# A change to a kernel

A Trainium2 kernel in raw Bass. Each change is traced through the code before it is run; then its result is given, and at the end why.

## The inputs

From the reference program:

~~~python
D_MODEL = 1024
BATCH = 1
SEQ = 256
DEPTH = 2
N_MIXERS = 2
DIFF_HEAD_DIM = 64
DIFF_HEADS = D_MODEL // (2 * DIFF_HEAD_DIM)
MOBA_HEAD_DIM = 64
MOBA_HEADS = D_MODEL // MOBA_HEAD_DIM
MOBA_BLOCK = 256
MOBA_TOPK = 3
Q_BLOCK = 128
MOBA_Q_CHUNK = 16
D_FF = 2816
N_EXPERTS = 8
TOP_K_EXPERTS = 2
D_EXPERT = 3584
NORM_EPS = 1e-6
SUBLN_EPS = 1e-5
N_DIFF_LAYERS = (DEPTH + 1) // 2
N_MOBA_LAYERS = DEPTH // 2
kernel_name = 'hybrid_diffattn_moba_moe_trunk'
_drawn_inputs = setup_inputs
def setup_inputs(seed: int = 0) -> dict:
    key = jax.random.key(seed)
    ks = jax.random.split(key, 18)
    D = D_MODEL
    nrm = jax.random.normal
    return {
        'x': nrm(ks[0], (BATCH, SEQ, D), jnp.float32),
        'norm_mix': 1.0 + 0.02 * nrm(ks[1], (DEPTH, D), jnp.float32),
        'norm_ffn': 1.0 + 0.02 * nrm(ks[2], (DEPTH, D), jnp.float32),
        'diff_w_qkv': nrm(ks[3], (N_DIFF_LAYERS, D, 3 * D), jnp.float32) * D ** -0.5,
        'diff_w_o': nrm(ks[4], (N_DIFF_LAYERS, D, D), jnp.float32) * D ** -0.5,
        'diff_lambda': 0.1 * nrm(ks[5], (N_DIFF_LAYERS, 4, DIFF_HEAD_DIM), jnp.float32),
        'diff_subln': 1.0 + 0.02 * nrm(ks[6], (N_DIFF_LAYERS, 2 * DIFF_HEAD_DIM), jnp.float32),
        'moba_w_qkv': nrm(ks[7], (N_MOBA_LAYERS, D, 3 * D), jnp.float32) * D ** -0.5,
        'moba_w_o': nrm(ks[8], (N_MOBA_LAYERS, D, D), jnp.float32) * D ** -0.5,
        'ffn_w_gate': nrm(ks[9], (N_DIFF_LAYERS, D, D_FF), jnp.float32) * D ** -0.5,
        'ffn_w_up': nrm(ks[10], (N_DIFF_LAYERS, D, D_FF), jnp.float32) * D ** -0.5,
        'ffn_w_down': nrm(ks[11], (N_DIFF_LAYERS, D_FF, D), jnp.float32) * D_FF ** -0.5,
        'moe_router': nrm(ks[12], (N_MOBA_LAYERS, D, N_EXPERTS), jnp.float32) * D ** -0.5,
        'moe_w_gate': nrm(ks[13], (N_MOBA_LAYERS, N_EXPERTS, D, D_EXPERT), jnp.float32) * D ** -0.5,
        'moe_w_up': nrm(ks[14], (N_MOBA_LAYERS, N_EXPERTS, D, D_EXPERT), jnp.float32) * D ** -0.5,
        'moe_w_down': nrm(ks[15], (N_MOBA_LAYERS, N_EXPERTS, D_EXPERT, D), jnp.float32) * D_EXPERT ** -0.5,
        'final_norm': 1.0 + 0.02 * nrm(ks[16], (D,), jnp.float32),
    }
def setup_inputs(seed=0):
    import zlib
    import numpy as np
    out = dict(_drawn_inputs(seed))
    spreads = {}
    factors = {}
    for name, (base, spread) in spreads.items():
        noise = np.random.default_rng([zlib.crc32(name.encode()), seed]).standard_normal(out[name].shape)
        drawn = base * np.exp(spread * noise) if base else spread * noise
        out[name] = __import__('jax').numpy.asarray(drawn.astype(out[name].dtype))
    for name, factor in factors.items():
        out[name] = (out[name] * factor).astype(out[name].dtype)
    return out
~~~

## The kernel

This version passes the check below. Parts that the changes do not touch are left out, as marked.

~~~python
import math
from contextlib import ExitStack
import numpy as np
import concourse.bass as bass
from concourse import mybir
F32 = mybir.dt.float32
F32R = mybir.dt.float32r
I32 = mybir.dt.int32
U32 = mybir.dt.uint32
ALU = mybir.AluOpType
ACT = mybir.ActivationFunctionType
AX = mybir.AxisListType
P = 128
GROUP = 512
RING = 7
# ... lines 16 to 18 left out
GS = 8
SLOT = GS * GROUP
BIG = 1e30
def trunk(nc, x, norm_mix, norm_ffn, diff_w_qkv, diff_w_o, diff_lambda, diff_subln, moba_w_qkv, moba_w_o,
          ffn_w_gate, ffn_w_up, ffn_w_down, moe_router, moe_w_gate, moe_w_up, moe_w_down, final_norm, out):
    _, T, D = x.shape
    TB = T // P
    KD = D // P
    FF = ffn_w_gate.shape[2]
    E, DE = moe_w_gate.shape[1], moe_w_gate.shape[3]
    W = 512
    NF = -(-FF // W)
    NE = DE // W
    FBW = W // P
    PAIRS = D // P
    UNITS = PAIRS * TB
    EPS, SUB_EPS, SUB = 1e-6, 1e-5, 1.0 - (0.8 - 0.6 * math.exp(0.0))
# ... lines 36 to 43 left out
    def rows(w, r, n):
        return w[0][r:r + n, :].rearrange("(g p) n -> p g n", p=P)
    QKV = [("qk", 0), ("v", 0), ("qk", 1), ("qk", 2), ("v", 1), ("qk", 3)]
# ... lines 47 to 51 left out
        for kind, j in QKV:
# ... lines 53 to 94 left out
    for c in range(1, NE, 2):
        item_slots += [(kind, c, 2, part) for kind in ("gate", "up") for part in range(2)]
        item_slots += [("down", d, 1, 0) for d in range(max(c - 2, 0), c)]
    item_slots += [("down", d, 1, 0) for d in range(NE - 2, NE)]
    item_slot = {key: j for j, key in enumerate(item_slots)}
    PAIRED = [(0, 1)] + [(c, 2) for c in range(1, NE, 2)]
    IS = len(item_slots)
    AHEAD_SLOTS = 2
    SHIFT = IS - AHEAD_SLOTS
    assert NE % 2
    IG = GS * IS
    KINDS = "sbsbsbs"
    LAST = len(KINDS)
    FEW = P // 2
    BIG_AT = [i for i in range(LAST) if KINDS[i] == "b"]
# ... lines 110 to 115 stand in the diff
    UP_END = {item_slot["up", c, wide, wide - 1]: (c, wide) for c, wide in PAIRED}
    TURN_AFTER = {item_slot["gate", 1, 2, 0]: [0], item_slot["down", 0, 1, 0]: [1, 2]}
    TURN_AFTER.update({item_slot["down", c - 2, 1, 0]: [c] for c in range(3, NE)})
    SCATTER_AT = {item_slot["gate", 3, 2, 0]: (0, 2), item_slot["gate", 5, 2, 0]: (2, 4)}
    assert LAST == E - 1 and FEW_AT[0] == 0 and len(FEW_AT) == 5
    assert IS % RING == 0 and IG % HL == 0 and all(g == GS for _, g in slots[-RING:])
    assert NG % 4 == 0 and all(g % 4 == 0 for _, g in slots)
    with ExitStack() as ctx:
        def sb(name, shape, dt=F32, stack=ctx):
            return stack.enter_context(nc.sbuf_tensor(name, shape, dt))
        def sem(name):
            return ctx.enter_context(nc.semaphore(name))
# ... lines 128 to 134 left out
        ahead = [sb("ahead0", [P, SLOT], F32, early)]
# ... lines 136 to 149 left out
        resT = sb("resT", [P, KD, T])
        rowbuf = sb("rowbuf", [P, TB, D])
        rt = sb("rt", [P, KD, E])
        ident = sb("ident", [P, P])
        ones = sb("ones", [P, P])
        before = sb("before", [P, P])
# ... lines 156 to 159 left out
        ssq = sb("ssq", [P, 2, TB])
        rstd = sb("rstd", [P, 2, TB])
# ... lines 162 to 179 left out
        val = sb("val", [P, TB, D], F32, attn)
        probs = sb("probs", [P, 2, 2, T], F32, attn)
        lam = probs[:, 0, 0, :].rearrange("p (a d) -> p a d", a=4)
        lam_prod = probs[:, 0, 1, 0:64]
        junk = sb("junk", [P, P], F32, attn)
        probsT = sb("probsT", [P, 2, 4, P], F32, attn)
        dist = sb("dist", [P, 3 * P], F32, attn)
# ... lines 187 to 195 stand in the diff
        ihi = sb("ihi", [P, KD, P], F32R)
        ilo = sb("ilo", [P, KD, P], F32R)
        few_in = resT[:, KD - 2:KD, :].rearrange("p c (k t) -> p (c k) t", t=FEW)
        diagonals = sb("diagonals", [P, 2, 2, TB, P])
        spare = diagonals[:, :, :, :, :].rearrange("p w a b n -> p (w a b n)")
        few_rows_of = spare[:, 0:W]
        spread = spare[:, W:W + T]
        squares_of = sb("squares_of", [P, D])
        few_hid = squares_of[:, :].rearrange("p (c k t) -> p c k t", k=FBW, t=P)
# ... lines 205 to 250 left out
        psA = ctx.enter_context(nc.psum_tensor("psA", [P, 2, W], F32))
        psB = ctx.enter_context(nc.psum_tensor("psB", [P, 2, W], F32))
        psY = ctx.enter_context(nc.psum_tensor("psY", [P, 4, W], F32))
        x_in = [sem(f"x_in{tb}") for tb in range(TB)]
        head_in = [sem(f"head_in{j}") for j in range(3)]
        gains_in = sem("gains_in")
        lam_in = sem("lam_in")
# ... lines 258 to 263 stand in the diff
        group_used = sem("group_used")
        ident_set = sem("ident_set")
        consts = sem("consts")
        scales_set = sem("scales_set")
        gains_T = sem("gains_T")
        gains_set = sem("gains_set")
        lam_exp = sem("lam_exp")
        lam_dot = sem("lam_dot")
        ssq_done = sem("ssq_done")
# ... lines 273 to 298 left out
        resT_set = sem("resT_set")
# ... lines 300 to 326 left out
        ihi_done = sem("ihi_done")
# ... lines 328 to 335 left out
        few_rows_set = sem("few_rows_set")
        diagonals_set = sem("diagonals_set")
# ... lines 338 to 344 left out
        scatter_mm = sem("scatter_mm")
        add_done = sem("add_done")
        m_silu = sem("m_silu")
        m_hid = sem("m_hid")
# ... lines 349 to 351 left out
        out_gained = sem("out_gained")
        out_first = sem("out_first")
        out_rows = sem("out_rows")
        stored = sem("stored")
# ... lines 356 to 404 left out
        def out_row(tb):
            return blocks(resT, tb * KD // TB, KD // TB)
# ... lines 407 to 411 left out
        def ring_at(i, j):
            if not isinstance(i, int) or i:
                return (NS + SHIFT + j) % RING
            return (NS + (j if j < RING else j - AHEAD_SLOTS)) % RING
        def slot_landed(i, j):
            r = ring_at(i, j)
            last = max(s for s in range(NS) if s % RING == r)
            if isinstance(i, int) and i == 0:
                return full_at[last] + 16 * ((j if j < RING else j - AHEAD_SLOTS) // RING + 1)
            in_first = sum(1 for n in range(SHIFT) if (NS + n) % RING == r)
            return (i - 1) * (16 * IS // RING) + full_at[last] + 16 * (in_first + j // RING + 1)
# ... lines 423 to 430 left out
        def hi_free(i, m):
            if m < HL:
                return used_at(0, GS * (RING + 1)) if i == BIG_AT[0] else used_at(i - 2, IG + m + 2 - HL)
            return used_at(i, m + 2 - HL)
        def hlo_at(i, c):
            return (i - few_before(i)) * NE + (c + 1)
        def ilo_at(i, k):
            return (i - few_before(i)) * KD + (k + 1)
        def few_at(i):
            return few_before(i) if isinstance(i, int) else i - len(BIG_AT)
        def y_parts(i):
# ... lines 442 to 447 stand in the diff
            return ap.rearrange("q (p g) -> q g p", p=P)
        def in_blocks(ap):
            return ap.rearrange("q (g p) -> q g p", p=P)
        def rows_of(i):
            return FEW if few(i) else P
# ... lines 453 to 457 left out
        PARTS = [(half, tb) for tb in range(TB) for half in range(2)]
        def turned(b, q):
            if b == 0:
                return psY[:, q, :]
# ... lines 462 to 475 left out
        def _(sp):
            for tb in range(TB):
                sp.dma_start(rowbuf[:, tb, :], x[0, tb * P:(tb + 1) * P, :]).then_inc(x_in[tb], 16)
            for s, (src, groups) in enumerate(slots):
                if s == 2:
                    sp.dma_start(lam, diff_lambda[0].partition_broadcast(P)).then_inc(lam_in, 16)
                    sp.dma_start(rt[:, :, :], moe_router[0].rearrange("(k p) e -> p k e", p=P)).then_inc(router_in, 16)
                if s >= RING:
                    sp.wait_ge(group_used, first_group[s - RING + 1])
                dst = ring[s % RING][:, 0:groups * GROUP]
                if s in paired:
                    dst = dst.rearrange("p (k a n) -> p k a n", a=2, n=T)
                    first = 0
                    if s == 0:
                        for j in range(3):
                            ks = slice(2 * j, 2 * j + 2)
                            for a in range(2):
                                sp.dma_start(dst[:, ks, a, :], src[:, ks, a, :]).then_inc(head_in[j], 16)
                        first = 6
                    for a in range(2):
                        sp.dma_start(dst[:, first:, a, :], src[:, first:, a, :]).then_inc(slot_full[s % RING], 16)
                else:
                    dst = dst.rearrange("p (k n) -> p k n", n=src.shape[2])
                    sp.dma_start(dst, src).then_inc(slot_full[s % RING], 16)
            used_past = sp.alloc_register("used_past")
            sp.reg_mov(used_past, NG + GS * (1 - RING))
            def load(i, j, dst, src):
                if is_ahead(i, j):
                    sp.dma_start(dst, src).then_inc(ahead_full[j - RING], 16)
                    return
# ... lines 506 to 511 stand in the diff
                    if first and j == RING:
                        sp.wait_ge(group_used, NG)
                    if first and j == RING + 1:
                        sp.wait_ge(logit_mm, 1)
                    if first and j == 2 * RING + AHEAD_SLOTS:
                        sp.reg_add(used_past, used_past, GS * AHEAD_SLOTS)
                    if kind == "down":
                        src = moe_w_down[0][e, c * W:(c + 1) * W, :]
                        if few(i) and c == 0:
                            src = src.rearrange("(h p g) n -> p h (g n)", p=P, g=2)
                        else:
                            src = src.rearrange("(p g) n -> p (g n)", p=P)
                    else:
                        w, rows = moe_w_gate if kind == "gate" else moe_w_up, D // wide
                        src = w[0][e, part * rows:(part + 1) * rows, c * W:(c + wide) * W].rearrange("(k p) n -> p k n", p=P)
# ... lines 527 to 533 stand in the diff
                e = sp.value_load(extra[0:1, 1 + i:2 + i], min_val=0, max_val=E - 1)
                item(i, e)
            n = n_items(sp)
# ... lines 537 to 547 stand in the diff
            def split_to(n):
                n = min(-(-n // lo_piece(n)) * lo_piece(n), NG)
                while split[0] < n:
                    m, size = split[0], hi_piece(split[0])
                    s, g = group_of[m]
                    if s == 0 and g < 6:
                        act.wait_ge(head_in[g // 2], 32)
                    elif s == 0 or g == 0:
                        act.wait_ge(slot_full[s % RING], full_at[s])
                    if m >= HL:
                        act.wait_ge(group_used, m + size - HL)
                    nc.scalar.copy(hi_of(m, size), part_of(ring, s, g, size)).then_inc(hi_done, size)
                    split[0] += size
            def squares(b, q):
# ... lines 562 to 567 left out
                part = raw_sq[q if b == 0 else min(q, 1)]
                nc.scalar.activation(part, blocks(resT, 2 * q, 2), ACT.Square, scale=D ** -0.5).then_inc(sq_done, 1)
            def normed_hi(b, q):
# ... lines 571 to 574 left out
                for a in range(2):
                    col = GAIN_ROW[NORM_OF[b]] + 2 * q + a
                    ins = nc.scalar.activation(xhi[:, 2 * q + a, :], raw_block(b, q)[:, a * T:(a + 1) * T], ACT.Copy,
                                               scale=gain_cols[:, col:col + 1])
                ins.then_inc(xhi_done, 1)
            def heads_hi(b, first, last):
                for q in range(first, last):
                    bank = turned(b, q)
                    act.wait_ge(turn_done, TURNS[b] + q + 1)
                    if b == 1:
                        ins = nc.scalar.activation(blocks(xhi, 2 * q, 2), bank, ACT.Copy,
                                                   scale=gain_cols[:, 4 * KD:4 * KD + 1])
# ... lines 587 to 589 left out
            def exps(layer, u):
                n = UNITS * layer + u
                keys = (u % TB + 1) * P
                for i in range(2):
                    act.wait_ge(min_done, 2 * n + i + 1)
                    ins = nc.scalar.activation(probs[:, u % 2, i, 0:keys], psY[:, i, 0:keys], ACT.Exp,
                                               scale=-1.0, bias=score_min[:, layer, u, i:i + 1],
                                               accum_out=prob_sum[:, layer, u, i:i + 1])
                ins.then_inc(exp_done, 1)
            def copy_probT(layer, u):
# ... lines 600 to 604 left out
                nc.scalar.copy(probsT[:, u % 2, 0:blocks, :], psY[:, 2, 0:blocks * P]).then_inc(probT_out, 1)
            def head_square(u):
                pair, tb = u // TB, u % TB
                at = tb * 2 + pair % 2
# ... lines 609 to 611 left out
                nc.scalar.activation(junk[:, :], rowbuf[:, tb, pair * P:(pair + 1) * P], ACT.Square,
                                     accum_out=head_ssq[:, pair // 2, at:at + 1]).then_inc(o_ssq, 1)
            def split_qk(layer, j):
# ... lines 615 to 617 left out
                for a, (dst, src) in enumerate(((q_hi, q_raw), (k_hi, k_raw))):
                    act.wait_ge(qk_raw, n + a + 1)
                    nc.scalar.copy(dst[j % 2][:, :, :], src[j % 2][:, :, :]).then_inc(qk_hi, 1)
            def copy_values(layer, idx):
# ... lines 622 to 624 left out
                ps = psA if idx % 2 == 0 else psB
                for tb in range(TB):
                    ins = nc.scalar.activation(val[:, tb, half * W:(half + 1) * W], ps[:, tb, :], ACT.Copy,
                                               scale=rstd_all[:, T + tb:T + tb + 1])
# ... lines 629 to 641 left out
            for layer in range(2):
# ... lines 643 to 653 left out
                for t in range(STEPS):
# ... lines 655 to 676 left out
                    for s in ends[layer][t]:
                        kind, j = QKV[s - s0]
# ... lines 679 to 728 left out
            def gather_hi(i, q):
                act.wait_ge(gather_mm, 2 * i + (q + 1))
                for a in range(4):
                    k, col = 4 * q + a, GAIN_ROW[3] + 4 * q + a
                    if isinstance(i, int) and i == 0:
                        to, at = few_in[:, k, :], first_bank(q)[:, a * P:a * P + FEW]
                    elif few(i):
                        to, at = few_in[:, k, :], slot_bank(1)[:, a * P + q * FEW:a * P + (q + 1) * FEW]
                    else:
                        to, at = ihi[:, k, :], slot_bank(q)[:, a * P:(a + 1) * P]
                    ins = nc.scalar.activation(to, at, ACT.Copy, scale=gain_cols[:, col:col + 1])
                ins.then_inc(ihi_done, 1)
            def gather_few_rows(i):
                if few(i):
                    act.wait_ge(few_rows_mm, few_at(i))
                    nc.scalar.copy(few_rows_of, slot_bank(0)).then_inc(few_rows_set, 1)
            def hidden_hi(i, c):
                act.wait_ge(m_hidT, i * NE + (c + 1))
                nc.scalar.copy(hhi[:, :, place_of(c)], psB[:, half_of(c), :].rearrange("p (b t) -> p b t", t=P)).then_inc(m_hhi, 1)
            def few_hidden(i, n):
                c, wide = PAIRED[n]
                act.wait_ge(m_hidT, i * NE + (c + wide))
# ... lines 751 to 754 left out
            def row_square(half, tb):
# ... lines 756 to 759 left out
                nc.scalar.activation(raw_sq[n % 2], row_bank(half, tb), ACT.Square, scale=D ** -0.5,
                                     accum_out=ssq[:, half, tb:tb + 1]).then_inc(sq_done, 1)
# ... lines 762 to 772 left out
            nc.scalar.copy(logitT[:, :], psA[0:2 * E, 0, 0:T]).then_inc(logitT_out, 1)
            act.wait_ge(rowT_mm, TB)
            nc.scalar.copy(rowbuf[:, :, 0:W], psY[:, 0:TB, :]).then_inc(rows_set, 1)
# ... lines 776 to 781 left out
            nc.scalar.copy(pos[:, 0:TB, :], psA[:, 0, 0:TB * E].rearrange("p (b e) -> p b e", e=E)).then_inc(pos_set, 1)
            for q in range(2):
                gather_hi(0, q)
            def result(i):
                act.wait_ge(group_used, used_at(i, IG))
                if not isinstance(i, int) or i:
                    act.wait_ge(scatter_mm, 4 * i)
                parts = y_parts(i)
                for half, part in enumerate(parts):
                    nc.scalar.copy(part, psY[:, 0 if few(i) else half, :]).then_inc(y_out, 2 // len(parts))
            def few_rows(i):
                first = isinstance(i, int) and i == 0
                if first:
                    act.wait_ge(rs_set, 1)
                for n, (c, wide) in enumerate(PAIRED):
                    if first and n == 3:
                        act.wait_ge(spread_T_mm, 1)
                        nc.scalar.copy(row_and_weight[:, :, :, :].rearrange("p w a t -> p (w a t)"),
                                       psY[:, 2:4, :].rearrange("p b n -> p (b n)")).then_inc(spread_T_set, 1)
# ... lines 801 to 810 stand in the diff
                if not few(i + 1):
                    item_split(i + 1, AHEAD // 2, AHEAD)
            def expert(i):
                done = AHEAD
                for j in range(IS):
                    stop = min(GS * (j + 1) + AHEAD + 2, IG)
# ... lines 817 to 820 left out
                    if j == IS - 3:
                        gather_few_rows(i + 1)
                    if j in GATE_END:
                        act.wait_ge(group_used, used_at(i, GS * (j + 1)))
                        c, wide = GATE_END[j]
                        for d in range(c, c + wide):
                            nc.scalar.activation(in_blocks(hid_of(d)), by_block(psA[:, half_of(d), :]), ACT.Silu).then_inc(m_silu, 1)
                for q in range(2):
                    gather_hi(i + 1, q)
                result(i)
            for i in range(LAST):
                if few(i):
                    few_rows(i)
                else:
                    expert(i)
# ... lines 836 to 852 stand in the diff
            def link(ins):
                links[0] += 1
                ins.then_inc(chain_pool, 1)
                pool.wait_ge(chain_pool, links[0])
            def select(ap, fill, op, base, pattern, per_row):
                return nc.gpsimd.affine_select(out=ap, in_=ap, compare_op=op, fill=fill, base=base,
                                               pattern=pattern, channel_multiplier=per_row)
            nc.gpsimd.memset(halfneg[:, :], -0.5)
            link(nc.gpsimd.memset(ident[:, :], 0.0))
            select(ident[:, :], 1.0, ALU.not_equal, 0, [[-1, P]], 1).then_inc(ident_set, 1)
# ... lines 863 to 881 left out
            nc.gpsimd.tensor_tensor(q_scale[:, 1, :], q_scale[:, 1, :], repeat(second_head[:, 0], 1, PAIRS),
                                    ALU.mult).then_inc(scales_set, 1)
            def root(norm, at):
                pool.wait_ge(norm_eps, norm + 1)
                nc.gpsimd.tensor_tensor(at, at, halfneg[:, 0:TB], ALU.pow).then_inc(norm_set, 1)
            root(0, rstd_all[:, T:T + TB])
            for q in range(4):
                pool.wait_ge(o_ssq, (q + 1) * UNITS // 4)
                at = head_rstd[:, q, :]
                link(nc.gpsimd.tensor_scalar(at, head_ssq[:, q, :], 1.0 / P, SUB_EPS, ALU.mult, ALU.add))
                nc.gpsimd.tensor_tensor(at, at, halfneg[:, 0:2 * TB], ALU.pow).then_inc(o_rstd, 1)
# ... lines 893 to 917 left out
            tt(sum_parts[:, :], ident[0:2 * E, 0:E], ident[0:2 * E, E:2 * E], ALU.add).then_inc(scales_set, 1)
# ... lines 919 to 1000 left out
            pool.wait_ge(group_used, NG)
# ... lines 1002 to 1006 left out
            def pick_rows(i):
                rows = rows_of(i)
# ... lines 1009 to 1022 left out
                tt(pick[:, :, 0:rows], equal[:, 0, :, 0:rows], equal[:, 1, :, 0:rows], ALU.add).then_inc(picks_set, 1)
            def spread_rows(i):
                pool.wait_ge(spread_T_set, 1)
                of = few_slot_at if few(i) else slot_at
                nc.gpsimd.tensor_copy(slot_now[:, :], of[:, i:i + 1] if isinstance(i, int) else of[:, bass.ds(i, 1)]).then_inc(slot_out, 1)
# ... lines 1028 to 1031 left out
                tt(same[:, :, :], same[:, :, :], weights_T, ALU.mult).then_inc(weighed, 1)
                pool.wait_ge(weighed, i + 1)
                if not isinstance(i, int) or i:
                    pool.wait_ge(scatter_mm, 4 * i)
                tt(spread, same[:, 0, :], same[:, 1, :], ALU.add).then_inc(spread_set, 1)
            pick_rows(1)
            for i in range(1, LAST):
                spread_rows(i - 1)
                pick_rows(i + 1)
            n = n_items(pool)
            with pool.Fori(LAST, n) as i:
                spread_rows(i - 1)
                pick_rows(i + 1)
# ... lines 1045 to 1054 stand in the diff
            links = [0]
            def link(ins):
                links[0] += 1
                ins.then_inc(chain_dve, 1)
                dve.wait_ge(chain_dve, links[0])
            halved = [0]
# ... lines 1061 to 1091 left out
            def add_squares(norm, q, part):
# ... lines 1093 to 1095 left out
                nc.vector.tensor_tensor(sq_first, sq_first, part, ALU.add).then_inc(sq_added, 1)
# ... lines 1097 to 1101 left out
            def norm_column(norm):
                dve.wait_ge(norm_mm, norm + 1)
                nc.vector.tensor_scalar(rstd_all[:, T:T + TB], psY[:, 3, T:T + TB], EPS, None, ALU.add).then_inc(norm_eps, 1)
# ... lines 1105 to 1113 left out
            def copy_qk(layer, idx):
                j = QKV[idx][1]
                dve.wait_ge(group_used, first_group[first_slot["qkv", layer] + idx + 1])
                if j >= 2:
                    dve.wait_ge(score_done, UNITS * layer + 4 * (j - 1))
                ps = psA if idx % 2 == 0 else psB
# ... lines 1120 to 1125 left out
                nc.vector.tensor_tensor(k_raw[j % 2][:, :, :], ps[:, 1, :].rearrange("p (a t) -> p a t", t=T),
                                        repeat(rstd_all[:, 0:T], 1, 2), ALU.mult).then_inc(qk_raw, 1)
# ... lines 1128 to 1337 left out
            for tb in range(TB):
                nc.vector.tensor_scalar(pick[:, tb, :].rearrange("p (a n) -> p a n", a=2), repeat(slotno[:, 0:FEW], 1, 2),
                                        psA[:, 0, tb * E:tb * E + 1], f(member[:, tb, 0:1]),
                                        ALU.is_equal, ALU.mult).then_inc(pick_set, 1)
# ... lines 1342 to 1345 left out
            def gather_lo(i, q, bank):
                dve.wait_ge(ihi_done, 2 * i + (q + 1))
                for a in range(4):
                    k, col = 4 * q + a, GAIN_ROW[3] + 4 * q + a
                    nc.vector.scalar_tensor_tensor(
                        out=ilo[:, k, :], in0=bank[:, a * P:(a + 1) * P], scalar=gain_cols[:, col:col + 1],
                        in1=f(ihi[:, k, :]), op0=ALU.mult, op1=ALU.subtract).then_inc(ilo_done, 1)
            def hidden_lo(i, c):
                dve.wait_ge(m_hhi, i * NE + (c + 1))
                nc.vector.tensor_tensor(hlo[:, :, place_of(c)], psB[:, half_of(c), :].rearrange("p (b t) -> p b t", t=P),
                                        f(hhi[:, :, place_of(c)]), ALU.subtract).then_inc(m_hlo, 1)
            def add_rows(i, first, last):
                for part in range(first, last):
                    half, tb = PARTS[part]
                    dve.wait_ge(scatter_mm, 4 * i + (part + 1))
                    r = rowbuf[:, tb, half * W:(half + 1) * W]
                    nc.vector.tensor_tensor(r, slot_bank(half), r, ALU.add).then_inc(add_done, 1)
            dve.wait_ge(norm_mm, 4)
            nc.vector.tensor_copy(rs_of_slot[:, :], psB[:, 1, 0:1]).then_inc(rs_set, 1)
            def few_rows(i):
                for n, (c, wide) in enumerate(PAIRED):
                    dve.wait_ge(m_silu, i * NE + (c + wide))
                    dve.wait_ge(group_used, used_at(i, GS * (item_slot["up", c, wide, wide - 1] + 1)))
                    up_, act_ = by_block(psB[:, 0, 0:wide * FEW_HALF]), in_blocks(few_act(n))
                    if isinstance(i, int) and i == 0:
                        nc.vector.scalar_tensor_tensor(out=act_, in0=up_, scalar=rs_of_slot[:, 0:1], in1=act_,
                                                       op0=ALU.mult, op1=ALU.mult).then_inc(m_hid, wide)
                        continue
                    nc.vector.tensor_tensor(act_, up_, act_, ALU.mult).then_inc(m_hid, wide)
# ... lines 1375 to 1380 left out
            def expert(i):
# ... lines 1382 to 1384 left out
                for j in range(IS):
# ... lines 1386 to 1390 left out
                    if j in UP_END:
                        dve.wait_ge(group_used, used_at(i, GS * (j + 1)))
                        c, wide = UP_END[j]
                        for d in range(c, c + wide):
                            dve.wait_ge(m_silu, i * NE + (d + 1))
                            nc.vector.tensor_tensor(in_blocks(hid_of(d)), by_block(psB[:, half_of(d), :]), in_blocks(hid_of(d)),
                                                    ALU.mult).then_inc(m_hid, 1)
                    if j in SCATTER_AT:
                        add_rows(i - 1, *SCATTER_AT[j])
            for i in range(LAST):
                if few(i):
                    few_rows(i)
                else:
                    expert(i)
# ... lines 1405 to 1422 stand in the diff
            def three(ps, xh, xl, wh, wl, start, stop, shared=False):
                mm(ps, xh, wh, start=start, stop=False, skip_group_check=shared)
                mm(ps, xh, wl, start=False, stop=False, skip_group_check=shared)
                return mm(ps, xl, wh, start=False, stop=stop, skip_group_check=shared)
            def turn_heads(b, first, last):
                for q in range(first, last):
                    if q < 2:
                        pe.wait_ge(v_done, 2 * ATTN.index(b) + 2)
# ... lines 1431 to 1450 left out
            def spread_norm(norm):
                pe.wait_ge(norm_diag, norm + 1)
                mm(psY[:, 3, 0:T], ones[:, :], hidT[:, 3, :], start=True, stop=True).then_inc(spread_mm, 1)
            def cols_group(s, g, b, ps):
# ... lines 1455 to 1461 left out
                ins.then_inc(group_used, 1)
            def turned_group(s, g, b, ps, w=W):
# ... lines 1464 to 1472 left out
                ins.then_inc(group_used, 1)
            def qkv_group(layer, idx, g):
                kind, j = QKV[idx]
                if g == 0 and idx >= 2:
                    last, at = QKV[idx - 2]
                    if last == "v":
                        pe.wait_ge(v_done, 2 * layer + at + 1)
                    else:
                        pe.wait_ge(qk_raw, 2 * (4 * layer + at) + 2)
# ... lines 1482 to 1530 left out
            def turn_probs(layer, u):
# ... lines 1532 to 1538 left out
                at = 0
# ... lines 1540 to 1678 left out
            mm(psB[:, 0, 0:E], count[:, 0, :], member[:, 1, :], start=False, stop=True).then_inc(pos_mm, 1)
# ... lines 1680 to 1687 left out
            def gather_rows(i, q):
                if q == 0:
                    pe.wait_ge(normed_set, 1)
                    pe.wait_ge(picks_set, i)
                    if not isinstance(i, int) or i >= 2:
                        pe.wait_ge(add_done, 4 * (i - 1))
                if few(i):
                    if q == 0:
                        for tb in range(TB):
                            for half in range(2):
                                ins = mm(slot_bank(0)[half * FEW:(half + 1) * FEW, :], pick[:, tb, 0:FEW],
                                         normed[:, tb, half * W:(half + 1) * W], start=tb == 0, stop=tb == TB - 1)
                        ins.then_inc(few_rows_mm, 1)
                    else:
                        pe.wait_ge(few_rows_set, few_at(i))
                        for a in range(4):
                            ins = nc.tensor.transpose(slot_bank(1)[:, a * P:(a + 1) * P], few_rows_of[:, a * P:(a + 1) * P],
                                                      ident[:, :])
                        ins.then_inc(gather_mm, 2)
                else:
                    for tb in range(TB):
                        for k in range(4 * q, 4 * q + 4):
                            ins = mm(slot_bank(q)[:, (k % 4) * P:(k % 4 + 1) * P], normed[:, tb, k * P:(k + 1) * P], pick[:, tb, :],
                                     start=tb == 0 and k % 4 == 0, stop=tb == TB - 1, skip_group_check=True)
                    ins.then_inc(gather_mm, 1)
            def spread_T():
                pe.wait_ge(diagonals_set, 1)
                for what in range(2):
                    for a in range(2):
                        for tb in range(TB):
                            at = (a * TB + tb) * P
                            ins = mm(psY[:, 2 + what, at:at + P], ones[:, :], diagonals[:, what, a, tb, :], start=True, stop=True)
                ins.then_inc(spread_T_mm, 1)
            def scatter(i, first, last):
                pe.wait_ge(y_out, 2 * i + 2)
                pe.wait_ge(spread_set, i + 1)
                if first:
                    pe.wait_ge(add_done, 4 * i + first)
                for half, tb in PARTS[first:last]:
                    cs = slice(tb * P, (tb + 1) * P)
                    if few(i):
                        rows = slice(half * FEW, (half + 1) * FEW)
                        s_, y = spread[rows, cs], y_parts(i)[0][rows, :]
                    else:
                        s_, y = spread[:, cs], y_parts(i)[half]
                    mm(slot_bank(half), s_, y, start=True, stop=True).then_inc(scatter_mm, 1)
            def hidden_turn(i, c):
                pe.wait_ge(m_hid, i * NE + (c + 1))
                for fb in range(FBW):
                    ins = nc.tensor.transpose(psB[:, half_of(c), fb * P:(fb + 1) * P], hid_of(c)[:, fb * P:(fb + 1) * P], ident[:, :])
                ins.then_inc(m_hidT, 1)
            def few_turn(i, n):
                c, wide = PAIRED[n]
                pe.wait_ge(m_hid, i * NE + (c + wide))
                for fb in range(2 * wide):
                    ins = nc.tensor.transpose(psB[:, 1, fb * P:(fb + 1) * P], few_act(n)[:, fb * P:(fb + 1) * P], ident[:, :])
                ins.then_inc(m_hidT, wide)
            def few_products(i, j):
                kind, c, wide, part = item_slots[j]
                raw = ahead[j - RING] if is_ahead(i, j) else ring[ring_at(i, j)]
                if kind == "gate" and c and part == 0:
                    pe.wait_ge(m_silu, i * NE + c)
                if kind == "down" and c == 0 and (not isinstance(i, int) or i):
# ... lines 1751 to 1763 stand in the diff
                    at = raw[:, g * GROUP:(g + 1) * GROUP]
                    if kind == "down":
                        k, half = g // 2, g % 2
                        if c == 0:
                            x = few_hid[:, 0, k % 2, k // 2 * FEW:(k // 2 + 1) * FEW]
                        else:
                            x = few_hid[:, (c + 1) // 2 % 2, k, (c + 1) % 2 * FEW:((c + 1) % 2 + 1) * FEW]
                        ins = mm(psY[half * FEW:(half + 1) * FEW, 0, :], x, at, start=c == 0 and k == 0,
                                 stop=c == NE - 1 and k == FBW - 1)
                    elif wide == 1:
                        ps = psA if kind == "gate" else psB
                        for half in range(2):
                            ins = mm(ps[half * FEW:(half + 1) * FEW, 0, 0:FEW_HALF], few_in[:, g, :],
                                     at[:, half * FEW_HALF:(half + 1) * FEW_HALF], start=g == 0, stop=g == KD - 1)
                    else:
                        ps, k, half = psA if kind == "gate" else psB, part * KD // 2 + g // 2, g % 2
                        ins = mm(ps[half * FEW:(half + 1) * FEW, 0, :], few_in[:, k, :], at, start=k == 0, stop=k == KD - 1)
                    if g % 2:
                        ins.then_inc(group_used, 2)
            def item_slot_products(i, j):
                kind, c, wide, part = item_slots[j]
                if kind == "gate" and c and part == 0:
                    pe.wait_ge(m_silu, i * NE + c)
# ... lines 1787 to 1792 left out
                for g in range(GS):
# ... lines 1794 to 1804 left out
                    else:
# ... lines 1806 to 1808 left out
                        ps = (psA if kind == "gate" else psB)[:, half, :]
                        ins = three(ps, ihi[:, k, :], ilo[:, k, :], wh, wl, k == 0, k == KD - 1)
                    if g % 2:
                        ins.then_inc(group_used, 2)
# ... lines 1813 to 1818 left out
            for tb in range(TB):
                ins = mm(psB[:, 1, 0:1], pick[:, tb, :], rstd[:, 0, tb:tb + 1], start=tb == 0, stop=tb == TB - 1)
            ins.then_inc(norm_mm, 1)
            def expert(i):
                for j in range(IS):
                    if j in SCATTER_AT:
                        scatter(i - 1, *SCATTER_AT[j])
# ... lines 1826 to 1841 stand in the diff
            for i in range(LAST):
                if few(i):
                    few_rows(i)
                else:
                    expert(i)
# ... lines 1847 to 1859 stand in the diff
    import concourse.bacc as bacc
    from concourse.bass_utils import run_bass_kernel_spmd
    nc = bacc.Bacc("TRN2", target_bir_lowering=False, num_devices=1)
    arrays, args = {}, []
    for name in _INS:
        a = np.ascontiguousarray(inputs[name])
        arrays[f"in_{name}"] = a
        args.append(nc.dram_tensor(f"in_{name}", a.shape, mybir.dt.from_np(a.dtype), kind="ExternalInput").ap())
    args.append(nc.dram_tensor("out", inputs["x"].shape, F32, kind="ExternalOutput").ap())
    trunk(nc, *args)
    return run_bass_kernel_spmd(nc, [arrays], core_ids=[0]).results[0]["out"]
~~~

## The check

Each version is built for the chip and then run in the instruction-level simulator with its race detector on. The run must end, and the outputs must be finite and agree with the reference within bounds. A version can fail by a data race, a semaphore race, a deadlock, NaN or inf, wrong values, a read of memory that it has not written, or a refusal by the build. The simulator fills memory that was never written with NaN and refuses most reads of bytes that still belong to an earlier tile. The race detector takes semaphore waits and drains, with what follows from them, as order. Queue order serves between TensorE's matmuls and transposes, except in the row-tile case below; on another engine it does not order a compute instruction's write after an earlier compute instruction's read, whatever the distance. It also counts as data races, when nothing orders them, two engines on one PSUM bank and 32-partition quadrant, reads included; two matmuls from different row tiles of one tiling mode into one bank and quadrant; and two Pool instructions in which different Q7 cores both read or both write the same 16 partitions, the cores being counted from each operand's start partition. A wait on an engine's compute instruction covers its earlier compute instructions. Most reads of SBUF or PSUM bytes last written under another tensor's name are refused, padding included.

## Change 1, to the kernel above

~~~diff
--- before.py
+++ after.py
@@ -110,6 +110,9 @@
     FEW_AT = [i for i in range(E) if i not in BIG_AT]
     FEW_HALF = W // 2
     MAX_ITEMS = E + 5
+    END_GATHER = [item_slot["gate", 5, 2, 0], item_slot["down", 3, 1, 0]]
+    SUM_AT = {item_slot["gate", 5, 2, 1]: (1, 0), item_slot["up", 5, 2, 0]: (0, 1), item_slot["up", 5, 2, 1]: (1, 1),
+              item_slot["down", 4, 1, 0]: (0, 0)}
     BIG_GATHER = [GS * (IS - 2), GS * (IS - 1) + 2]
     FEW_GATHER = [GS * (IS - 3), GS * (IS - 2)]
     GATE_END = {item_slot["gate", c, wide, wide - 1]: (c, wide) for c, wide in PAIRED}
@@ -187,9 +190,9 @@
         rstd_all = sb("rstd_all", [P, T + TB], F32, attn)
         attn.close()
         hidT = sb("hidT", [P, FBW, T])
-        gain = hidT[:, :, :].rearrange("p b n -> p (b n)")
         early = ExitStack()
         ahead.append(sb("ahead1", [P, SLOT], F32, early))
+        gain = ahead[1][:, 0:D]
         early.close()
         hhi = sb("hhi", [P, FBW, T], F32R)
         hlo = sb("hlo", [P, FBW, T], F32R)
@@ -258,6 +261,7 @@
         gain_in = sem("gain_in")
         router_in = sem("router_in")
         slot_full = [sem(f"slot_full{r}") for r in range(RING)]
+        piece_full = [sem(f"piece_full{k}") for k in range(FBW - 1)]
         ahead_full = [sem(f"ahead_full{a}") for a in range(AHEAD_SLOTS)]
         hi_done = sem("hi_done")
         lo_done = sem("lo_done")
@@ -442,6 +446,13 @@
             if few(i):
                 return [blocks(resT, 4, 2)]
             return [out_row(0)[:, half * W:(half + 1) * W] for half in range(2)]
+        def scatters(i):
+            if not isinstance(i, int):
+                return {item_slot[kind, 3, 2, 0]: (2 * a, 2 * a + 2) for a, kind in enumerate(("gate", "up"))}
+            return SCATTER_AT
+        def sum_bank(half, tb):
+            return psY[:, 1 + half, :] if tb else psA[:, half, :]
+        GAINED = [(0, 1), (0, 0), (1, 0), (1, 1)]
         def few_act(n):
             return blocks(hidT, n % 2 * 2, 2)[:, 0:PAIRED[n][1] * FEW_HALF]
         def by_block(ap):
@@ -506,6 +517,12 @@
                 sp.wait_ge(group_used, used_past)
                 sp.dma_start(dst, src).then_inc(slot_full[ring_at(i, j)], 16)
                 sp.reg_add(used_past, used_past, GS)
+            def load_pieces(i, j, dst, src):
+                sp.wait_ge(group_used, used_past)
+                for k in range(FBW):
+                    landed = piece_full[k] if k < FBW - 1 else slot_full[ring_at(i, j)]
+                    sp.dma_start(dst[:, k * D:(k + 1) * D], src[:, k * D:(k + 1) * D]).then_inc(landed, 16)
+                sp.reg_add(used_past, used_past, GS)
             def item(i, e):
                 for j, (kind, c, wide, part) in enumerate(item_slots):
                     first = isinstance(i, int) and i == 0
@@ -527,7 +544,10 @@
                     dst = (ahead[j - RING] if is_ahead(i, j) else ring[ring_at(i, j)])[:, :]
                     if len(src.shape) == 3:
                         dst = dst.rearrange("p (k n) -> p k n", n=src.shape[2])
-                    load(i, j, dst, src)
+                    if j == IS - 1 and not isinstance(i, int):
+                        load_pieces(i, j, dst, src)
+                    else:
+                        load(i, j, dst, src)
             item(0, 0)
             sp.wait_ge(table_set, 1)
             for i in range(1, LAST):
@@ -537,11 +557,11 @@
             with sp.Fori(LAST, n) as i:
                 e = sp.value_load(extra[0:1, bass.ds(i + 1, 1)], min_val=0, max_val=E - 1)
                 item(i, e)
+            sp.dma_start(gain, final_norm.partition_broadcast(P)).then_inc(gain_in, 16)
             for tb in range(TB):
-                sp.wait_ge(out_first, tb + 1)
                 sp.wait_ge(out_rows, tb + 1)
-                sp.dma_start(out[0, tb * P:(tb + 1) * P, :], out_row(tb)).then_inc(stored, 16)
-            sp.wait_ge(stored, 16 * TB)
+                sp.dma_start(out[0, tb * P:(tb + 1) * P, W:D], out_row(tb)[:, W:D]).then_inc(stored, 16)
+            sp.wait_ge(stored, 16 * 2 * TB)
         @block.scalar
         def _(act):
             split = [0]
@@ -801,10 +821,16 @@
                     act.wait_ge(group_used, used_at(i, GS * (item_slot["gate", c, wide, wide - 1] + 1)))
                     nc.scalar.activation(in_blocks(few_act(n)), by_block(psA[:, 0, 0:wide * FEW_HALF]), ACT.Silu,
                                          scale=rs_of_slot[:, 0:1] if first else 1.0).then_inc(m_silu, wide)
+                    if not isinstance(i, int) and n == 3:
+                        for q in range(2):
+                            gather_hi(i + 1, q)
                     few_hidden(i, n)
-                gather_few_rows(i + 1)
-                for q in range(2):
-                    gather_hi(i + 1, q)
+                    if not isinstance(i, int) and n == 2:
+                        gather_few_rows(i + 1)
+                if isinstance(i, int):
+                    gather_few_rows(i + 1)
+                    for q in range(2):
+                        gather_hi(i + 1, q)
                 if not few(i + 1):
                     item_split(i + 1, 0, AHEAD // 2)
                 result(i)
@@ -836,17 +862,19 @@
             n = n_items(act)
             with act.Fori(LAST, n) as i:
                 few_rows(i)
-            act.dma_start(gain, final_norm.partition_broadcast(P)).then_inc(gain_in, 16)
             for part, (half, tb) in enumerate(PARTS):
-                act.wait_ge(add_done, 4 * n + (part - 3))
-                cs = slice(half * W, (half + 1) * W)
-                nc.scalar.activation((spare if tb else squares_of)[:, cs], rowbuf[:, tb, cs], ACT.Square, scale=D ** -0.5,
-                                     accum_out=ssq[:, half, tb:tb + 1]).then_inc(ssq_done, 1)
+                act.wait_ge(scatter_mm, 4 * n + (part - 3))
+                if tb and not half:
+                    act.wait_ge(out_gained, GAINED.index((half, tb)) + 1)
+                nc.scalar.activation((rowbuf[:, 1, :] if tb else squares_of)[:, half * W:(half + 1) * W], sum_bank(half, tb),
+                                     ACT.Square, scale=D ** -0.5, accum_out=ssq[:, half, tb:tb + 1]).then_inc(ssq_done, 1)
             for tb in range(TB):
                 act.wait_ge(rstd_done, tb + 1)
-                act.wait_ge(out_gained, tb + 1)
+                act.wait_ge(out_gained, GAINED.index((0, tb)) + 1)
                 part = out_row(tb)[:, 0:W]
                 nc.scalar.activation(part, part, ACT.Copy, scale=rstd[:, 1, tb:tb + 1]).then_inc(out_first, 1)
+                act.wait_ge(out_first, tb + 1)
+                act.dma_start(out[0, tb * P:(tb + 1) * P, 0:W], part).then_inc(stored, 16)
         @block.gpsimd
         def _(pool):
             links = [0]
@@ -1045,10 +1073,8 @@
             spread_rows(n - 1)
             for tb in range(TB):
                 at = rstd[:, 1, tb:tb + 1]
-                pool.wait_ge(ssq_done, 2 * tb + 1)
-                link(nc.gpsimd.tensor_scalar(at, ssq[:, 0, tb:tb + 1], EPS, None, ALU.add))
                 pool.wait_ge(ssq_done, 2 * tb + 2)
-                link(tt(at, at, ssq[:, 1, tb:tb + 1], ALU.add))
+                link(nc.gpsimd.tensor_scalar(at, ssq[:, 0, tb:tb + 1], ssq[:, 1, tb:tb + 1], EPS, ALU.add, ALU.add))
                 tt(at, at, halfneg[:, 0:1], ALU.pow).then_inc(rstd_done, 1)
         @block.vector
         def _(dve):
@@ -1405,18 +1431,18 @@
             n = n_items(dve)
             with dve.Fori(LAST, n) as i:
                 few_rows(i)
-            for part, (half, tb) in enumerate(PARTS):
-                dve.wait_ge(scatter_mm, 4 * n + (part - 3))
-                ps, r = psA[:, half, :] if tb else psY[:, 2 + half, :], rowbuf[:, tb, half * W:(half + 1) * W]
-                nc.vector.tensor_tensor(r, ps, r, ALU.add).then_inc(add_done, 1)
             dve.wait_ge(gain_in, 16)
-            dve.wait_ge(add_done, 4 * n)
-            for tb in range(TB):
-                nc.vector.tensor_tensor(out_row(tb)[:, 0:W], rowbuf[:, tb, 0:W], gain[:, 0:W], ALU.mult).then_inc(out_gained, 1)
+            for half, tb in GAINED:
+                dve.wait_ge(scatter_mm, 4 * n + (PARTS.index((1, tb)) - 3))
+                if (half, tb) != GAINED[0]:
+                    dve.wait_ge(ssq_done, PARTS.index((half, tb)) + 1)
+                cs = slice(half * W, (half + 1) * W)
+                nc.vector.tensor_tensor(out_row(tb)[:, cs], sum_bank(half, tb), gain[:, cs], ALU.mult).then_inc(out_gained, 1)
             for tb in range(TB):
                 dve.wait_ge(rstd_done, tb + 1)
-                nc.vector.scalar_tensor_tensor(out=out_row(tb)[:, W:D], in0=rowbuf[:, tb, W:D], scalar=rstd[:, 1, tb:tb + 1],
-                                               in1=gain[:, W:D], op0=ALU.mult, op1=ALU.mult).then_inc(out_rows, 1)
+                dve.wait_ge(out_gained, GAINED.index((1, tb)) + 1)
+                part = out_row(tb)[:, W:D]
+                nc.vector.tensor_scalar(part, part, rstd[:, 1, tb:tb + 1], None, ALU.mult).then_inc(out_rows, 1)
         @block.tensor
         def _(pe):
             mm = nc.tensor.matmul
@@ -1751,13 +1777,19 @@
                     pe.wait_ge(y_out, 2 * i)
                 if kind == "down":
                     pe.wait_ge(m_hhi, i * NE + (c + 1))
+                pieces = j == IS - 1 and not isinstance(i, int)
                 if is_ahead(i, j):
                     pe.wait_ge(ahead_full[j - RING], 16)
-                else:
+                elif not pieces:
                     pe.wait_ge(slot_full[ring_at(i, j)], slot_landed(i, j))
                 for g in range(GS):
                     m = GS * j + g
-                    if m in FEW_GATHER:
+                    if pieces and g % 2 == 0:
+                        if g // 2 < FBW - 1:
+                            pe.wait_ge(piece_full[g // 2], 16 * (i - (LAST - 1)))
+                        else:
+                            pe.wait_ge(slot_full[ring_at(i, j)], slot_landed(i, j))
+                    if isinstance(i, int) and m in FEW_GATHER:
                         gather_rows(i + 1, FEW_GATHER.index(m))
                     if j == 0 and g % 4 == 0:
                         pe.wait_ge(ihi_done, 2 * i + g // 4 + 1)
@@ -1826,16 +1858,28 @@
                     item_slot_products(i, j)
                     for c in TURN_AFTER.get(j, []):
                         hidden_turn(i, c)
+            def start_sum(i, half, tb):
+                pe.wait_ge(add_done, 4 * i)
+                if half and tb:
+                    pe.wait_ge(few_rows_set, few_at(i + 1))
+                elif not half and not tb:
+                    pe.wait_ge(m_hid, i * NE + NE)
+                mm(sum_bank(half, tb), ident[:, :], rowbuf[:, tb, half * W:(half + 1) * W], start=True, stop=False,
+                   skip_group_check=True)
             def few_rows(i):
                 turns = {item_slot["gate", 1, 2, 0]: 0}
                 for n in range(1, len(PAIRED)):
                     turns[item_slot["down", max(PAIRED[n][0] - 2, 0), 1, 0]] = n
                 for j in range(IS):
-                    if j in SCATTER_AT:
+                    if j in scatters(i):
                         if not isinstance(i, int) or i:
-                            scatter(i - 1, *SCATTER_AT[j])
+                            scatter(i - 1, *scatters(i)[j])
                         elif SCATTER_AT[j][0]:
                             spread_T()
+                    if not isinstance(i, int) and j in END_GATHER:
+                        gather_rows(i + 1, END_GATHER.index(j))
+                    if not isinstance(i, int) and j in SUM_AT:
+                        start_sum(i, *SUM_AT[j])
                     few_products(i, j)
                     if j in turns:
                         few_turn(i, turns[j])
@@ -1847,13 +1891,12 @@
             n = n_items(pe)
             with pe.Fori(LAST, n) as i:
                 few_rows(i)
-            pe.wait_ge(ihi_done, 2 * n + 2)
             pe.wait_ge(spread_set, n)
             pe.wait_ge(y_out, 2 * n)
             for half, tb in PARTS:
-                ps, rows = (psA if tb else psY[:, 2:4, :])[:, half, :], slice(half * FEW, (half + 1) * FEW)
-                mm(ps, spread[rows, tb * P:(tb + 1) * P], y_parts(n - 1)[0][rows, :], start=True,
-                   stop=True).then_inc(scatter_mm, 1)
+                rows = slice(half * FEW, (half + 1) * FEW)
+                mm(sum_bank(half, tb), spread[rows, tb * P:(tb + 1) * P], y_parts(n - 1)[0][rows, :], start=False, stop=True,
+                   skip_group_check=True).then_inc(scatter_mm, 1)
 _INS = ["x", "norm_mix", "norm_ffn", "diff_w_qkv", "diff_w_o", "diff_lambda", "diff_subln", "moba_w_qkv", "moba_w_o",
         "ffn_w_gate", "ffn_w_up", "ffn_w_down", "moe_router", "moe_w_gate", "moe_w_up", "moe_w_down", "final_norm"]
 def kernel(**inputs):
~~~

### Trace

1. The hunks, in order.
 - Constants: `END_GATHER`, `SUM_AT` (item slots).
 - `gain` moves from `hidT` to `ahead[1][:, 0:D]`.
 - Three `piece_full` semaphores.
 - `scatters`, `sum_bank` (psA 0/1, psY 1/2), `GAINED`.
 - SP: `load_pieces` for the last slot of a loop item; gain DMA after the loop; stores of columns W:D only.
 - ACT few_rows: in loop items the next gather's copies move earlier. ACT tail: squares from PSUM, stores of columns 0:W.
 - Pool: one `tensor_scalar` with a pointer scalar and EPS.
 - DVE tail: gained products straight from PSUM.
 - PE: piece waits, moved gathers and scatters, `start_sum`, accumulating final products without the `ihi_done` wait.

2. Slot numbers. NE = 7. With gate 0 and up 0 in front (those lines are left out), the slots are 0 g0, 1 u0, 2-3 g1, 4-5 u1, 6 d0, 7-8 g3, 9-10 u3, 11 d1, 12 d2, 13-14 g5, 15-16 u5, 17 d3, 18 d4, 19 d5, 20 d6. So IS = 21, which agrees with `IS % RING == 0`. `END_GATHER` = [13, 17]. `SUM_AT` = 14 (1,0) psA 1; 15 (0,1) psY 1; 16 (1,1) psY 2; 18 (0,0) psA 0. Loop scatters are at 7 and 9.

3. Does `gain` meet live bytes? ahead1 is 16 KiB, released by `early.close()`, and hhi, hlo, ihi, ilo (4 KiB each) follow. The first 4 KiB are hhi. Among the items the last to write it is `hidden_hi`, used by big items, and the last big item is 5. SP reaches the gain DMA after waits on `used_past` for item 7 and later, which lie past every group of item 5. The last writer is the DMA under ahead1's name and DVE reads under that name after `gain_in` 16. It closes. Dropping the alias of hidT also takes the DMA away from `few_act`. No space is added.

4. Pieces. Slot 20 is down, c = 6, so `src` is [128, 4096] and `dst` is 2-D. Piece k covers columns 1024k to 1024k+1023, which are groups 2k and 2k+1. PE waits at g = 0, 2, 4 on `piece_full[g // 2]` for 16*(i-6): i = 7 gives 16, i = 8 gives 32. At g = 6 it waits on `slot_full`, which still rises by 16 per slot. Could piece k of item i+1 fill item i's wait? Its load waits on `group_used`, which follows PE's waits. Closed. `used_past` still advances by GS once.

5. PE in loop item i = 7. Slot 7: scatter(6, 0, 2) needs `y_out` 14 and `spread_set` 7. Pool gives the latter from `spread_rows(6)`, which needs `scatter_mm` 24, the scatters of item 5. Slot 9: scatter(6, 2, 4) needs `add_done` 26, the first two adds of item 6. Slot 13: the gather for 8 needs `add_done` 28. Where DVE calls `add_rows` in few_rows is left out. If the calls follow pairs 1 and 2, DVE needs up slots 5 and 10 respectively. Slot 9 then finds 26 and slot 13 finds 28, with no cycle. A later position would hang, but the printed lines do not show one. The old scatter at 13 already demanded the first pair of adds before slot 13.

6. ACT in the same item. After `few_hidden(7, 2)`, whose turn follows slot 11, it waits for `few_rows_mm`, made before slot 13's products, and sets `few_rows_set` to 5. `few_at(8)` = 8-3 = 5, the gathers for 2, 4, 6, 7, 8. Then silu for n = 3 after slot 14. Slot 16's `start_sum` waits on `few_rows_set` 5, already given. Slot 17's transposes use slot_bank(1), then `gather_hi` runs twice, then `few_hidden` n = 3 waits for the turn after slot 17. Slot 17's down 3 needs `m_hhi` 7*7+4, supplied with n = 2. Slot 19 needs n = 3, whose turn follows 17. No cycle. Is `few_in` overwritten too early? Its last reader is slot 16, before the transposes that raise `gather_mm`. Closed.

7. Sum banks. The old tail used psY 2:4 behind `ihi_done`, and `spread_T` uses the same pair, so the slot banks are taken as psY 2 and 3. psY 2 is restarted at slot 16 only after ACT's `few_rows_set`. psY 3 alone takes the transposes, so the removed `ihi_done` wait protected a bank no longer written. psY 1 is idle in few items. psA 1 is idle too, since few gates use psA 0. psA 0 at slot 18 waits on `m_hid` i*7+7, which DVE gives after `m_silu`, hence after ACT's last read. Nothing touches these four banks with start=True between the last `start_sum` and the final products. The Trainium skill's PSUM page says start=False adds where the bits are set, so the sum is row + scatter. In earlier loop items the abandoned sums are simply restarted or overwritten.

8. Row contents: `add_done` 4*i means items up to i-1 are in `rowbuf`; for i = n-1 the tail adds item n-1. Later DVE adds to `rowbuf` wait on `scatter_mm` issued after the `start_sum` reads. Row tiles: within its sum each bank gets one full-array product and then one 64-row product, never two different row tiles of one mode; the scatters that wrote psY 2 before are behind `start_sum`'s wait on `add_done` 4*i. With no loop item the sums would never start. However, LAST = E-1 and item 0 takes expert 0, so eight experts give n of at least 8 if each has an item; the table's lines are left out.

9. Tail on PSUM. PE part p raises `scatter_mm` to 4n+(p-3). ACT squares psA 0, psA 1, then waits `out_gained` 1, then psY 1 and psY 2. DVE starts with (0,1) on psY 1 at `scatter_mm` 4n, then psA 0 after `ssq_done` 1, psA 1 after 2, psY 2 after 4. Each bank is read by one engine before the other. ACT part 2 needs only DVE's first product, which needs no `ssq_done`, so there is no deadlock.

10. Tail on SBUF. `out_row(1)` spans resT blocks 4-7: blocks 4-5 are y, read by all final products, and DVE writes there only at `scatter_mm` 4n. Blocks 6-7 are `few_in`, last written by ACT's `gather_hi(n)`; DVE's (1,1) waits `ssq_done` 4, later on ACT. `squares_of` is `few_hid`, whose PE readers precede `scatter_mm`. `rowbuf[:, 1, :]` as a square dump follows all `start_sum` reads. Spread is no longer near any dump.

11. Scales and stores. Pool waits `ssq_done` 2 and 4, adds both halves and EPS in one instruction on SBUF fp32 [P,1] operands, links, then the power. ACT scales columns 0:W after `out_gained` 2 (tb 0) and 1 (tb 1), waits its own `out_first`, and stores. DVE scales W:D after `out_gained` 3 and 4, and SP stores. The four stores give 64 = 16*2*TB.

12. The riskiest new accesses are the early sums in psY 2 and psA 0, closed by `pe.wait_ge(few_rows_set, few_at(i + 1))` and `pe.wait_ge(m_hid, i * NE + NE)`. The remaining doubt is the unseen position of `add_rows` against the earlier scatter and gather, which would show as a hang. No fault follows from the printed lines, so the forecast is a pass.

Verdict before the run: it passes the check (chance of passing: 83 in 100).

### Result

The version passed the check. It also gave the right result on a Trainium2 chip.

## Why change 1 passed

A near version failed with a data race:

~~~text
RaceCondition: Single-core race (core 0)
WRITE(resT) without proper synchronization with prior op READ(resT) which is PE instruction #6129, but this WRITE is only synchronized with PE instructions through #6128.
Prior Instruction I-12164 :  PE Matmult out=[dt.float32@psY_set+1024:[[2048, 128], [1, 512]]] in=[dt.float32@resT_set+132096:[[2048, 64], [1, 512]], dt.float32@diagonals_set+66176:[[1024, 64], [1, 128]]] start_tensor_calc=False stop_tensor_calc=True tile_size=(64, 128) tile_position=(64, 0)  update:S[scatter_mm]++1
[cut]
~~~

From that version to this one:

~~~diff
--- before.py
+++ after.py
@@ -1434,5 +1434,5 @@
             dve.wait_ge(gain_in, 16)
             for half, tb in GAINED:
-                dve.wait_ge(scatter_mm, 4 * n + (PARTS.index((half, tb)) - 3))
+                dve.wait_ge(scatter_mm, 4 * n + (PARTS.index((1, tb)) - 3))
                 if (half, tb) != GAINED[0]:
                     dve.wait_ge(ssq_done, PARTS.index((half, tb)) + 1)
~~~

The easiest place to break is DVE's first gained product, `GAINED[0]` = (0, 1). It writes `out_row(1)[:, 0:W]`, resT blocks 4 and 5, where `y_parts(n - 1)[0]` also lies, and all four final products read that y. In `PARTS` order (0, 1) is index 2 and (1, 1) is index 3. The passing line waits for `4 * n + (PARTS.index((1, tb)) - 3)` = 4n, so the last product has finished reading.

The near version waited for index 2, 4n-1, which covers the products up to the one into its own bank, but not the last. Its message names the uncovered reader. The read at resT+132096 is 64 rows of 2048 plus 1024, so rows from 64 of block 4. The diagonals operand at 66176 is 64*1024+640, which is `spread` for tb = 1. The output psY+1024 is bank 2, `sum_bank(1, 1)`. That is PE #6129, one past the covered #6128. The message does not print the writer; it is likely DVE's (0, 1) product, the only one whose wait that diff changes to an effect on blocks 4 and 5. The rule, that a write must be ordered after every earlier reader of the same bytes on another engine, comes from the message and the skill's account of unsynchronised engines.

The trace in hindsight. The forecast was right. Step 10 decided it, with step 9 supplying the value: DVE writes blocks 4-5 "only at `scatter_mm` 4n", and (1, 1) at index 3 gives exactly 4n. Step 12 ranks the early sums as riskiest, while the near run failed at the access step 10 closed. Step 5 rested on the left-out place of `add_rows`, step 7 on the left-out definition of `slot_bank`, and step 8 on the left-out table behind `n_items`. The result settles that step 5's order does not hang, that no bank conflict arises from step 7's guess, and that the sums start on the checked input.

To carry over. When a change writes output over a buffer that also feeds the last matmuls, check that the write waits for the last matmul that reads the buffer, and not only for the one that fills the bank being copied.
